# A change to a kernel

A Trainium2 kernel in Tile for eight cores. Each change is traced through the code before it is run; then its result is given, and at the end why.

## The inputs

From the reference program:

~~~python
D_MODEL = 2048
BATCH = 1
SEQ = 256
DEPTH = 1
N_MIXERS = 2
N_META = 16
CONV_WIDTH = 31
HEAD_DIM = 64
N_HEADS = D_MODEL // HEAD_DIM
N_KV_HEADS = N_HEADS // 8
GROUP = N_HEADS // N_KV_HEADS
WINDOW = 128
BLOCK = 128
N_BUCKETS = 32
MAX_DISTANCE = 128
D_FF = ((8 * D_MODEL + 3 * 256 - 1) // (3 * 256)) * 256
QKV_WIDTH = (N_HEADS + 2 * N_KV_HEADS) * HEAD_DIM
RMS_EPS = 1e-6
LN_EPS = 1e-5
NEG_INF = -1e30
kernel_name = 'hybrid_conformer_conv_swa_sink_block'
_drawn_inputs = setup_float32
def setup_float32(seed: int = 0) -> dict:
    key = jax.random.key(0)
    ks = list(jax.random.split(key, 24))
    n_conv = len(range(0, DEPTH, N_MIXERS))
    n_attn = len(range(1, DEPTH, N_MIXERS))
    D, F, H = D_MODEL, D_FF, N_HEADS * HEAD_DIM
    def nrm(k, shape, scale):
        return jax.random.normal(k, shape, jnp.float32) * scale
    def gain(k, shape):
        return 1.0 + nrm(k, shape, 0.02)
    return {
        'x': nrm(ks[0], (BATCH, SEQ, D), 1.0),
        'meta_tokens': nrm(ks[1], (N_META, D), 1.0),
        'rel_bias': nrm(ks[2], (N_BUCKETS, N_HEADS), 0.5),
        'conv_w_in': nrm(ks[3], (n_conv, D, 2 * D), D ** -0.5),
        'conv_b_in': nrm(ks[4], (n_conv, 2 * D), 0.02),
        'conv_w_dw': nrm(ks[5], (n_conv, CONV_WIDTH, D), CONV_WIDTH ** -0.5),
        'conv_b_dw': nrm(ks[6], (n_conv, D), 0.02),
        'conv_ln_g': gain(ks[7], (n_conv, D)),
        'conv_ln_b': nrm(ks[8], (n_conv, D), 0.02),
        'conv_w_out': nrm(ks[9], (n_conv, D, D), D ** -0.5),
        'conv_b_out': nrm(ks[10], (n_conv, D), 0.02),
        'attn_w_qkv': nrm(ks[11], (n_attn, D, QKV_WIDTH), D ** -0.5),
        'attn_b_qkv': nrm(ks[12], (n_attn, QKV_WIDTH), 0.02),
        'attn_sinks': nrm(ks[13], (n_attn, N_HEADS), 0.5),
        'attn_w_o': nrm(ks[14], (n_attn, H, D), H ** -0.5),
        'attn_b_o': nrm(ks[15], (n_attn, D), 0.02),
        'norm_mix_pre': gain(ks[16], (DEPTH, D)),
        'norm_mix_post': gain(ks[17], (DEPTH, D)),
        'norm_ffn_pre': gain(ks[18], (DEPTH, D)),
        'norm_ffn_post': gain(ks[19], (DEPTH, D)),
        'ffn_w_gate': nrm(ks[20], (DEPTH, D, F), D ** -0.5),
        'ffn_w_up': nrm(ks[21], (DEPTH, D, F), D ** -0.5),
        'ffn_w_down': nrm(ks[22], (DEPTH, F, D), F ** -0.5),
    }
def setup_float32(seed=0):
    import zlib
    import numpy as np
    out = dict(_drawn_inputs(seed))
    spreads = {}
    factors = {'conv_b_in': 3.016,
     'conv_ln_g': 2.866,
     'conv_ln_b': 3.44,
     'norm_mix_pre': 3.159,
     'norm_mix_post': 3.411,
     'norm_ffn_pre': 3.412,
     'norm_ffn_post': 17.952,
     'conv_b_dw': 4.245,
     'conv_b_out': 4.488}
    for name, (base, spread) in spreads.items():
        noise = np.random.default_rng([zlib.crc32(name.encode()), seed]).standard_normal(out[name].shape)
        drawn = base * np.exp(spread * noise) if base else spread * noise
        out[name] = jnp.asarray(drawn.astype(out[name].dtype))
    for name, factor in factors.items():
        out[name] = (out[name] * factor).astype(out[name].dtype)
    return out
def setup_inputs():
    return {k: jnp.asarray(v).astype(jnp.bfloat16) for k, v in setup_float32(0).items()}
~~~

## The kernel

This version passes the check below.

~~~python
from concourse import mybir
import concourse.bass as bass
C8 = ("core_a", "core_b", "hbm")
BF = mybir.dt.bfloat16
F32 = mybir.dt.float32
ALU = mybir.AluOpType
ACT = mybir.ActivationFunctionType
AXX = mybir.AxisListType.X
E = mybir.EngineType
D = 2048
KT = 16
OWN = 256
FF = 704
W = 31
RMS_EPS = 1e-6
LN_EPS = 1e-5
PARTS = ((0, 384), (384, FF))
def input_shard_spec():
    return {
        "conv_w_dw": (None, None, C8),
        "conv_b_dw": (None, C8),
        "conv_ln_g": (None, C8),
        "conv_ln_b": (None, C8),
        "conv_w_out": (None, None, C8),
        "conv_b_out": (None, C8),
        "norm_mix_post": (None, C8),
        "norm_ffn_pre": (None, C8),
        "ffn_w_gate": (None, None, C8),
        "ffn_w_up": (None, None, C8),
        "ffn_w_down": (None, C8, None),
    }
def kernel(tc, ins, outs):
    nc = tc.nc
    groups = [list(range(8))]
    with tc.sbuf_pool(name="cst", bufs=1) as cst, tc.sbuf_pool(name="wk", bufs=2) as wk, tc.psum_pool(
        name="pacc", bufs=6
    ) as pacc, tc.psum_pool(name="pt", bufs=2) as pt:
        def sb(name, shape, dt=BF):
            return cst.tile(shape, dt, name=name)
        stg = [sb(f"stg{h}", [128, 8, 2, 6], F32) for h in range(2)]
        actg = [[sb(f"actg{h}{m}", [128, 8, 128]) for m in range(2)] for h in range(2)]
        s1g = [sb(f"s1g{h}", [128, 8], F32) for h in range(2)]
        s2g = [sb(f"s2g{h}", [128, 8], F32) for h in range(2)]
        htg = [[sb(f"htg{h}{m}", [128, 8, 128]) for m in range(2)] for h in range(2)]
        hres = [sb(f"hres{h}", [128, OWN]) for h in range(2)]
        rsa = sb("rsa", [128, 8, OWN])
        rsg = [sb(f"rsg{n}", [128, 512]) for n in range(3)] + [sb(f"rsg{n}", [128, OWN]) for n in (3, 4)]
        fin = [sb(f"fin{h}", [128, 8, OWN]) for h in range(2)]
        xnb = [sb(f"xnb{m}", [128, 8, 128]) for m in range(2)]
        sxg = sb("sxg", [128, 8], F32)
        every = stg + s1g + s2g + hres + fin + xnb + [sxg]
        for h in range(2):
            every += actg[h] + htg[h]
        every += rsg + [rsa]
        idf = sb("idf", [128, 128], F32)
        nc.gpsimd.memset(idf[:], 0.0)
        nc.gpsimd.affine_select(
            out=idf[:], in_=idf[:], compare_op=ALU.not_equal, fill=1.0, base=0,
            pattern=[[-1, 128]], channel_multiplier=1,
        )
        with tc.manual_schedule(engines={E.PE, E.Activation, E.DVE, E.Pool, E.SP}), tc.collective(
            replica_groups=groups, shared_outs=[t[:] for t in every], sems=34
        ) as cc:
            free = iter(cc.sems)
            def send(dst, src, **how):
                s = next(free)
                inc = cc.remote_dma_broadcast_einops(dst, src, remote_sem=s, **how)
                cc.wait_inc(s, inc, acquire=[dst])
            x = ins["x"][0]
            xt = [sb(f"xt{q}", [128, 512]) for q in range(4)]
            xm = sb("xm", [128, OWN])
            cva = sb("cva", [16, 128])
            cvb = sb("cvb", [12, 128])
            wdw = sb("wdw", [W + 1, OWN])
            brow = sb("brow", [128, OWN])
            nc.sync.dma_start(out=cva[:], in_=ins["norm_mix_pre"][0].rearrange("(k p) -> k p", p=128))
            nc.scalar.dma_start(out=xt[0][:], in_=x[0:128, 0:512])
            nc.sync.dma_start(out=xt[1][:], in_=x[0:128, 512:1024])
            nc.scalar.dma_start(out=xm[:], in_=ins["meta_tokens"][:, :].rearrange("t (j c) -> (t j) c", j=8))
            nc.scalar.dma_start(out=xt[2][:], in_=x[0:128, 1024:1536])
            nc.scalar.dma_start(out=xt[3][:], in_=x[0:128, 1536:2048])
            nc.gpsimd.dma_start(out=wdw[0:W, :], in_=ins["conv_w_dw"][0])
            nc.gpsimd.dma_start(out=wdw[W : W + 1, :], in_=ins["conv_b_dw"][:, :])
            for v, i in (("conv_ln_g", 2), ("conv_ln_b", 4), ("norm_ffn_pre", 6)):
                nc.gpsimd.dma_start(out=cvb[i : i + 2, :], in_=ins[v][0].rearrange("(k p) -> k p", p=128))
            pid = nc.sync.partition_id()
            warm = sb("warm", [128, 256])
            nc.vector.memset(warm[:], 1.0)
            act_warm = sb("act_warm", [128, 2], F32)
            nc.vector.memset(act_warm[:], 0.0)
            nhalf = sb("nhalf", [128, 2], F32)
            nc.vector.memset(nhalf[:], -0.5)
            nc.scalar.activation(out=act_warm[:, 0:1], in_=act_warm[:, 1:2], func=ACT.Silu)
            wps = pt.tile([128, 256], F32, name="wps", tag="t")
            def warmup(n):
                for _ in range(n):
                    nc.tensor.matmul(wps[:], lhsT=warm[:, 0:128], rhs=warm[:], start=True, stop=True)
            warmup(9)
            up = sb("up", [128, 2, 30 + 272])
            at = [sb(f"at{h}", [128, 6, 128]) for h in range(2)]
            nc.vector.memset(up[:, :, 0:30], 0.0)
            for h in range(2):
                nc.vector.memset(at[h][64:128, 5, :], 0.0)
            nc.vector.memset(brow[:].bitcast(F32), 0.0)
            idb = sb("idb", [128, 128])
            nc.vector.tensor_copy(idb[:], idf[:])
            mk = sb("mk", [128, 64])
            nc.vector.tensor_tensor(out=mk[:], in0=idf[:, 0:64], in1=idf[:, 64:128], op=ALU.add)
            two = sb("two", [128, 128])
            nc.vector.memset(two[:], 2.0)
            wi = [sb(f"wi{c}", [128, 4, 2, OWN]) for c in range(4)]
            win = ins["conv_w_in"][0].rearrange("(kt p) (h n) -> p kt h n", p=128, h=2)
            bin_ = ins["conv_b_in"][0].rearrange("(h n) -> h n", h=2)
            for c in range(4):
                for h in range(2):
                    nc.sync.dma_start(
                        out=wi[c][:, :, h, :], in_=win[:, 4 * c : 4 * c + 4, h, bass.ds(pid * OWN, OWN)]
                    )
                if c == 1:
                    own = bass.ds(pid * OWN, OWN)
                    for i, src in ((0, bin_[1, own]), (10, bin_[0, own]), (8, ins["norm_mix_pre"][0, own])):
                        nc.sync.dma_start(out=cvb[i : i + 2, :], in_=src.rearrange("(k p) -> k p", p=128))
            xo = [sb(f"xo{h}", [128, OWN]) for h in range(2)]
            nc.sync.dma_start(out=xo[1][:], in_=x[128:256, bass.ds(pid * OWN, OWN)])
            wo = sb("wo", [128, KT, OWN])
            wos = ins["conv_w_out"][0].rearrange("(kt p) n -> p kt n", p=128)
            gmp = sb("gmp", [128, OWN])
            wg = [sb(f"wg{k}", [128, FF]) for k in range(KT)]
            wu = [sb(f"wu{k}", [128, FF]) for k in range(KT)]
            gfp = sb("gfp", [128, OWN])
            wd = sb("wd", [128, 6, D])
            wds = ins["ffn_w_down"][0]
            stream = []
            for c in range(4):
                stream.append((wo[:, 4 * c : 4 * c + 4, :], wos[:, 4 * c : 4 * c + 4, :]))
            stream.append((xo[0][:], x[0:128, bass.ds(pid * OWN, OWN)]))
            stream.append((gmp[:], ins["norm_mix_post"][0:1, :].broadcast_to([128, OWN])))
            for k in range(KT):
                m, r = k // 8, k % 8
                rows = slice(256 * r + 128 * m, 256 * r + 128 * m + 128)
                stream.append((wg[k][:], ins["ffn_w_gate"][0][rows, :]))
                stream.append((wu[k][:], ins["ffn_w_up"][0][rows, :]))
            stream.append((gfp[:], ins["norm_ffn_post"].rearrange("o (g c) -> o g c", g=8).broadcast_to([16, 8, OWN])))
            for n in range(4):
                cs_ = slice(512 * n, 512 * n + 512)
                for k in (0, 2):
                    stream.append(
                        (wd[:, k : k + 2, cs_], wds[128 * k : 128 * k + 256, cs_].rearrange("(k p) n -> p k n", p=128))
                    )
                stream.append((wd[:, 4, cs_], wds[512:640, cs_]))
                stream.append((wd[0:64, 5, cs_], wds[640:FF, cs_]))
            stream = iter(stream)
            def load(n, gate):
                for i in range(n):
                    nxt = next(stream, None)
                    if nxt is None:
                        return
                    d = nc.sync.dma_start(out=nxt[0], in_=nxt[1])
                    if i == 0 and gate is not None:
                        tc.add_manual_dep(
                            d.ins,
                            gate.ins.name,
                            mybir.DependencyInfo(mybir.DependencyClass.Sync, mybir.DependencyReason.DATA),
                            reason="weights after the exchange",
                        )
            def rpow(dst, v):
                nc.gpsimd.tensor_tensor(out=dst, in0=v, in1=nhalf[:, 0:1], op=ALU.pow)
            def mean_eps(src, scale, eps, n):
                v = wk.tile([128, 1], F32, name="v")
                j = wk.tile([128, 8], F32, name="vj")
                nc.vector.tensor_scalar(
                    out=j[:, 0:n], in0=src, scalar1=scale, scalar2=eps, op0=ALU.mult, op1=ALU.add, accum_out=v[:]
                )
                return v
            def affine1(src, scale, eps):
                v = wk.tile([128, 1], F32, name="v1")
                nc.vector.tensor_scalar(out=v[:], in0=src, scalar1=scale, scalar2=eps, op0=ALU.mult, op1=ALU.add)
                return v
            junk_a = sb("junk_a", [128, 512])
            junk_v = sb("junk_v", [128, 512])
            xn = sb("xn", [128, KT, 144])
            gpre = sb("gpre", [128, 16], F32)
            cvt = sb("cvt", [128, 12], F32)
            hbig, lng, lnb, gffn = cvt[:, 0:2], cvt[:, 2:4], cvt[:, 4:6], cvt[:, 6:8]
            gown, bia = cvt[:, 8:10], cvt[:, 10:12]
            dwt = sb("dwt", [128, 2, W + 1])
            dg = [sb(f"dg{m}", [128, W + 1, 64]) for m in range(2)]
            def dg_pool(m, i):
                p = slice(64 * i, 64 * i + 64)
                nc.gpsimd.affine_select(
                    out=dg[m][p], in_=dwt[p, m, :].unsqueeze(2).broadcast_to([64, W + 1, 64]),
                    compare_op=ALU.is_equal, fill=0.0, base=0, pattern=[[0, W + 1], [-1, 64]], channel_multiplier=1,
                )
            def dg_dve(m, lo, hi):
                nc.vector.tensor_tensor(
                    out=dg[m][:, lo:hi], in0=dwt[:, m, lo:hi].unsqueeze(2).broadcast_to([128, hi - lo, 64]),
                    in1=mk[:].unsqueeze(1).broadcast_to([128, hi - lo, 64]), op=ALU.mult,
                )
            sq = sb("sq", [128, 4], F32)
            dgx = [sb(f"dgx{h}", [128, 128]) for h in range(2)]
            def sq_act(q):
                nc.scalar.activation(out=junk_a[:], in_=xt[q][:], func=ACT.Square, accum_out=sq[:, q : q + 1])
            def sq_dve(q):
                nc.vector.scalar_tensor_tensor(
                    out=junk_v[:], in0=xt[q][:], scalar=1.0, in1=xt[q][:],
                    op0=ALU.mult, op1=ALU.mult, accum_out=sq[:, q : q + 1],
                )
            def xpose(q, pool=pt, tag="t"):
                tp = pool.tile([128, 4, 128], BF, name="tp", tag=tag)
                for j in range(4):
                    nc.tensor.transpose(tp[:, j, :], xt[q][:, 128 * j : 128 * j + 128], idb[:])
                return tp
            def evac(q, tp, eng, lo=0, hi=4):
                if eng == "v":
                    nc.vector.tensor_tensor(
                        out=xn[:, 4 * q + lo : 4 * q + hi, 16:144], in0=tp[:, lo:hi, :],
                        in1=gpre[:, 4 * q + lo : 4 * q + hi].unsqueeze(2).broadcast_to([128, hi - lo, 128]),
                        op=ALU.mult,
                    )
                else:
                    for j in range(lo, hi):
                        nc.scalar.activation(
                            out=xn[:, 4 * q + j, 16:144], in_=tp[:, j, :], func=ACT.Copy,
                            scale=gpre[:, 4 * q + j : 4 * q + j + 1],
                        )
            def dwt_t(m):
                dwt_p = pt.tile([128, W + 1], BF, name="dwt_p", tag="t")
                nc.tensor.transpose(dwt_p[:], wdw[:, 128 * m : 128 * m + 128], idb[0 : W + 1, 0 : W + 1])
                nc.vector.tensor_scalar(
                    out=dwt[:, m, :], in0=dwt_p[:], scalar1=0.5, scalar2=None, op0=ALU.mult
                )
            gp_p = pt.tile([128, 16], BF, name="gp_p", tag="t")
            nc.tensor.transpose(gp_p[:], cva[:], idb[0:16, 0:16])
            nc.vector.tensor_copy(gpre[:], gp_p[:])
            t0_ = xpose(0, pacc, "acc")
            evac(0, t0_, "v")
            t1_ = xpose(1, pacc, "acc")
            evac(1, t1_, "a")
            tpm = pt.tile([128, 2, 128], BF, name="tpm", tag="t")
            for m in range(2):
                nc.tensor.transpose(tpm[:, m, :], xm[:, 128 * m : 128 * m + 128], idb[:])
            for m in range(2):
                nc.vector.tensor_tensor(
                    out=xn[:].rearrange("p (j m) t -> p m j t", m=2)[:, m, :, 0:16],
                    in0=tpm[:, m, :].rearrange("p (t j) -> p j t", j=8),
                    in1=gpre[:].rearrange("p (j m) -> p m j", m=2)[:, m, :].unsqueeze(2).broadcast_to([128, 8, 16]),
                    op=ALU.mult,
                )
            t2_ = xpose(2)
            evac(2, t2_, "v")
            wps = pacc.tile([128, 256], F32, name="wps", tag="acc")
            warmup(3)
            dwt_t(0)
            acc = {}
            for q in range(4):
                sq_act(q)
            sm = sb("sm", [128, 1], F32)
            tsm = sb("tsm", [128, 16], F32)
            nc.vector.tensor_reduce(out=tsm[:], in_=idf[:].rearrange("p (t g) -> p t g", g=8), axis=AXX, op=ALU.add)
            same = sb("same", [128, 128], F32)
            nc.vector.tensor_copy(
                same[:].rearrange("p (t g) -> p t g", g=8), tsm[:].unsqueeze(2).broadcast_to([128, 16, 8])
            )
            def s1_alloc(h):
                n = (144, 128)[h]
                acc[h] = [
                    [pacc.tile([128, n], F32, name=f"acc{i}{m}", tag="acc") for m in range(2)] for i in range(2)
                ]
            ORD = (tuple(range(KT)), tuple(range(0, KT, 2)) + tuple(range(1, KT, 2)))
            def s1_mm(h, j, i, m):
                k = ORD[h][j]
                rhs = xn[:, k, :] if h == 0 else xnb[k % 2][:, k // 2, :]
                nc.tensor.matmul(
                    acc[h][i][m][:], lhsT=wi[k // 4][:, k % 4, i, 128 * m : 128 * m + 128],
                    rhs=rhs, start=(j == 0), stop=(j == KT - 1),
                )
            def s1_k(h, js):
                for j in js:
                    for i in range(2):
                        for m in range(2):
                            s1_mm(h, j, i, m)
            def s1_tail(h, js, m):
                for i in (1, 0):
                    for j in js:
                        s1_mm(h, j, i, m)
            NT = (144, 128)
            rb = [sb(f"rb{h}", [128, NT[h]], F32) for h in range(2)]
            gr = [[[sb(f"gr{h}{i}{m}", [128, NT[h]], F32) for m in range(2)] for i in range(2)] for h in range(2)]
            tha = [[[sb(f"tha{h}{i}{m}", [128, NT[h]], F32) for m in range(2)] for i in range(2)] for h in range(2)]
            def glu_scale(h, i, m):
                nc.vector.tensor_tensor(out=gr[h][i][m][:], in0=acc[h][i][m][:], in1=rb[h][:], op=ALU.mult)
            def glu_act(h, i, m):
                if i == 1:
                    nc.scalar.activation(
                        out=tha[h][1][m][:], in_=gr[h][1][m][:], func=ACT.Tanh, bias=hbig[:, m : m + 1], scale=0.5
                    )
                else:
                    nc.scalar.activation(
                        out=tha[h][0][m][:], in_=gr[h][0][m][:], func=ACT.Identity, bias=bia[:, m : m + 1]
                    )
            def glu_part(h, i, m):
                glu_scale(h, i, m)
                glu_act(h, i, m)
            def glu_mul(h, m):
                lo = (30, 174)[h]
                nc.vector.scalar_tensor_tensor(
                    out=up[:, m, lo : lo + NT[h]], in0=tha[h][1][m][:], scalar=1.0, in1=tha[h][0][m][:],
                    op0=ALU.add, op1=ALU.mult,
                )
            cp = {}
            st = [sb(f"st{h}", [128, 2, 6], F32) for h in range(2)]
            def conv(h, m):
                t0 = 16 + 128 * h
                cb = [pacc.tile([128, 128], F32, name=f"cb{i}", tag="acc") for i in range(2)]
                for q in range(16):
                    for i in range(2):
                        p = slice(64 * i, 64 * i + 64)
                        for j in range(2):
                            k = 2 * q + j
                            rhs = up[p, m, t0 + k : t0 + k + 128] if k < W else two[p, :]
                            nc.tensor.matmul(
                                cb[i][64 * j : 64 * j + 64, :], lhsT=dg[m][p, k, :], rhs=rhs,
                                start=(q == 0), stop=(q == 15),
                            )
                return cb
            def conv_ev(h, m, cb):
                ev = [sb(f"ev{h}{m}{i}", [128, 128]) for i in range(2)]
                nc.vector.tensor_copy(ev[0][:], cb[0][:])
                nc.scalar.copy(out=ev[1][:], in_=cb[1][:])
                return ev
            def conv_sum(h, m, ev):
                cp[h, m] = pacc.tile([128, 128], F32, name=f"cp{m}", tag="acc")
                for i in range(2):
                    nc.tensor.matmul(cp[h, m][:, 64 * i : 64 * i + 64], lhsT=ev[i][:], rhs=mk[:], start=True, stop=True)
            def stats(h, m):
                return nc.vector.bn_stats(out=st[h][:, m, :], in_=cp[h, m][:])
            def send_stats(h):
                send(stg[h][:], st[h][:], repeat="R p m j -> S p R m j")
            mvr = {}
            def ln_stats(h):
                mv = sb(f"mv{h}", [128, 2], F32)
                nc.vector.bn_aggr(out=mv[:], in_=stg[h][:])
                v = affine1(mv[:, 1:2], 1.0, LN_EPS)
                rs = sb(f"rs{h}", [128, 1], F32)
                rpow(rs[:], v[:])
                mvr[h] = (mv, rs)
            ys = {}
            def ln_y(h, m):
                mv, rs = mvr[h]
                ys[h, m] = sb(f"y{h}{m}", [128, 128])
                return nc.vector.tensor_scalar(
                    out=ys[h, m][:], in0=cp[h, m][:], scalar1=mv[:, 0:1], scalar2=rs[:],
                    op0=ALU.subtract, op1=ALU.mult,
                )
            def ln_t(h):
                for m in range(2):
                    yp = pt.tile([128, 128], BF, name="yp", tag="t")
                    nc.tensor.transpose(yp[:], ys[h, m][:], idb[:])
                    a = sb(f"a{h}{m}", [128, 128])
                    i = nc.scalar.activation(
                        out=a[:], in_=yp[:], func=ACT.Silu, bias=lnb[:, m : m + 1], scale=lng[:, m : m + 1]
                    )
                    send(actg[h][m][:], a[:], repeat="R p t -> S p R t")
                return i
            po, u2, hb = {}, {}, {}
            def wout_pe(h, m):
                if m == 0:
                    po[h] = pacc.tile([128, OWN], F32, name="po", tag="acc")
                    nc.tensor.matmul(po[h][:], lhsT=warm[:, 0:128], rhs=brow[:], start=True, stop=False)
                for r in range(8):
                    i = nc.tensor.matmul(
                        po[h][:], lhsT=actg[h][m][:, r, :], rhs=wo[:, 2 * r + m, :], start=False,
                        stop=(m == 1 and r == 7),
                    )
                return i
            def wout_post(h):
                j1 = wk.tile([128, OWN], BF, name="j1")
                s1 = sb(f"s1{h}", [128, 1], F32)
                nc.scalar.activation(out=j1[:], in_=po[h][:], func=ACT.Square, accum_out=s1[:])
                send(s1g[h][:], s1[:], repeat="R p o -> S p (R o)")
                u2[h] = sb(f"u2{h}", [128, OWN], F32)
                nc.vector.tensor_tensor(out=u2[h][:], in0=po[h][:], in1=gmp[:], op=ALU.mult)
            r1s = {}
            def h_r1(h):
                v = mean_eps(s1g[h][:], 1.0 / D, RMS_EPS, 8)
                r1s[h] = sb(f"r1{h}", [128, 1], F32)
                rpow(r1s[h][:], v[:])
                hb[h] = sb(f"hb{h}", [128, OWN])
            def h_hb(h, m):
                c = slice(128 * m, 128 * m + 128)
                return nc.vector.scalar_tensor_tensor(
                    out=hb[h][:, c], in0=u2[h][:, c], scalar=r1s[h][:], in1=xo[h][:, c], op0=ALU.mult, op1=ALU.add
                )
            def h_t(h):
                for m in range(2):
                    hp = pt.tile([128, 128], BF, name="hp", tag="t")
                    nc.tensor.transpose(hp[:], hb[h][:, 128 * m : 128 * m + 128], idb[:])
                    hg = sb(f"hg{h}{m}", [128, 128])
                    i = nc.scalar.activation(out=hg[:], in_=hp[:], func=ACT.Copy, scale=gffn[:, m : m + 1])
                    send(htg[h][m][:], hg[:], repeat="R p t -> S p R t")
                return i
            s2 = {}
            def h_rest(h):
                j2 = wk.tile([128, OWN], BF, name="j2")
                s2[h] = sb(f"s2{h}", [128, 1], F32)
                nc.scalar.activation(out=j2[:], in_=hb[h][:], func=ACT.Square, accum_out=s2[h][:])
                send(s2g[h][:], s2[h][:], repeat="R p o -> S p (R o)")
                send(hres[h][:], hb[h][:], rearrange="R (S t) c -> S (t R) c", sizes={"t": 16})
            r2s = {}
            def r2(h):
                v = mean_eps(s2g[h][:], 1.0 / D, RMS_EPS, 8)
                r2s[h] = sb(f"r2{h}", [128, 1], F32)
                rpow(r2s[h][:], v[:])
            pgu = {}
            def gu_mm(h, p, ks):
                lo, hi = PARTS[p]
                if ks[0] == 0:
                    pgu[h, p] = [pacc.tile([128, hi - lo], F32, name=f"pg{j}", tag="acc") for j in range(2)]
                for k in ks:
                    for o, w in zip(pgu[h, p], (wg, wu)):
                        nc.tensor.matmul(
                            o[:], lhsT=htg[h][k // 8][:, k % 8, :], rhs=w[k][:, lo:hi],
                            start=(k == 0), stop=(k == KT - 1),
                        )
            fas = {}
            def gu_act(h, p):
                lo, hi = PARTS[p]
                n = hi - lo
                sg = wk.tile([128, 384], F32, name="sg")
                nc.scalar.activation(out=sg[:, 0:n], in_=pgu[h, p][0][:], func=ACT.Silu, scale=r2s[h][:])
                fas[h, p] = sb(f"fa{h}{p}", [128, n])
                nc.vector.scalar_tensor_tensor(
                    out=fas[h, p][:], in0=pgu[h, p][1][:], scalar=r2s[h][:], in1=sg[:, 0:n],
                    op0=ALU.mult, op1=ALU.mult,
                )
            def gu_t(h, p):
                lo, hi = PARTS[p]
                n = hi - lo
                tp2 = pt.tile([128, 3, 128], BF, name="tp2", tag="t")
                for j in range(3):
                    w_ = min(128, n - 128 * j)
                    nc.tensor.transpose(tp2[0:w_, j, :], fas[h, p][:, 128 * j : 128 * j + w_], idb[:])
                k0, full = lo // 128, n // 128
                nc.vector.tensor_copy(at[h][:, k0 : k0 + full, :], tp2[:, 0:full, :])
                if n % 128:
                    nc.scalar.copy(out=at[h][0 : n % 128, k0 + full, :], in_=tp2[0 : n % 128, full, :])
            dba = sb("dba", [128, D])
            def down_a(n):
                pd = [pacc.tile([128, 256], F32, name=f"pd{i}", tag="acc") for i in range(2)]
                for k in range(6):
                    for i in range(2):
                        nc.tensor.matmul(
                            pd[i][:], lhsT=at[0][:, k, :], rhs=wd[:, k, 512 * n + 256 * i : 512 * n + 256 * i + 256],
                            start=(k == 0), stop=(k == 5),
                        )
                nc.scalar.copy(out=dba[:, 512 * n : 512 * n + 256], in_=pd[0][:])
                nc.vector.tensor_copy(dba[:, 512 * n + 256 : 512 * n + 512], pd[1][:])
            def send_a():
                send(rsa[:], dba[:], rearrange="R (S t) (g c) -> S (t g) R c", sizes={"t": 16, "g": 8})
            def sum_a():
                pf[0] = sb("pfa", [128, OWN], F32)
                nc.vector.tensor_reduce(
                    out=pf[0][:], in_=rsa[:].rearrange("p r c -> p c r"), axis=AXX, op=ALU.add
                )
            def down_b(n):
                pd = [pacc.tile([128, 256], F32, name=f"pd{i}", tag="acc") for i in range(2)]
                for k in range(6):
                    for i in range(2):
                        nc.tensor.matmul(
                            pd[i][:], lhsT=at[1][:, k, :], rhs=wd[:, k, 512 * n + 256 * i : 512 * n + 256 * i + 256],
                            start=(k == 0), stop=(k == 5),
                        )
                db = sb(f"db{n}", [128, 512])
                nc.scalar.copy(out=db[:, 0:256], in_=pd[0][:])
                nc.vector.tensor_copy(db[:, 256:512], pd[1][:])
                send(rsg[n][:], db[:], rearrange="R (S t) c -> S (R t) c", sizes={"t": 16})
            def down_last(i):
                pd = [pacc.tile([128, 128], F32, name=f"pe{j}", tag="acc") for j in range(2)]
                for k in range(6):
                    for j in range(2):
                        c = 1536 + 256 * i + 128 * j
                        nc.tensor.matmul(
                            pd[j][:], lhsT=at[1][:, k, :], rhs=wd[:, k, c : c + 128], start=(k == 0), stop=(k == 5),
                        )
                db = sb(f"dbl{i}", [128, 256])
                nc.scalar.copy(out=db[:, 0:128], in_=pd[0][:])
                nc.vector.tensor_copy(db[:, 128:256], pd[1][:])
                send(rsg[3 + i][:], db[:], rearrange="R (S t) c -> S (R t) c", sizes={"t": 16})
            pf = {}
            def fin_mm(gs):
                if gs[0] == 0:
                    pf[1] = pt.tile([128, OWN], F32, name="pf", tag="t")
                for g in gs:
                    rhs = rsg[g // 2][:, 256 * (g % 2) : 256 * (g % 2) + 256] if g < 6 else rsg[g - 3][:]
                    nc.tensor.matmul(
                        pf[1][:], lhsT=sel[:, g].rearrange("p t g -> p (t g)"), rhs=rhs,
                        start=(g == 0), stop=(g == 7),
                    )
            s3s, fgs = {}, {}
            def fin_sq(h):
                j3 = wk.tile([128, OWN], BF, name="j3")
                s3s[h] = sb(f"s3{h}", [128, 1], F32)
                nc.scalar.activation(out=j3[:], in_=pf[h][:], func=ACT.Square, accum_out=s3s[h][:])
                fgs[h] = sb(f"fg{h}", [128, OWN], F32)
                nc.vector.tensor_tensor(out=fgs[h][:], in0=pf[h][:], in1=gfp[:], op=ALU.mult)
            def fin_end(h):
                ps = pt.tile([128, 1], F32, name="ps", tag="t")
                nc.tensor.matmul(ps[:], lhsT=same[:], rhs=s3s[h][:], start=True, stop=True)
                v = affine1(ps[:], 1.0 / D, RMS_EPS)
                r3 = sb(f"r3{h}", [128, 1], F32)
                rpow(r3[:], v[:])
                fo = sb(f"fo{h}", [128, OWN])
                nc.vector.scalar_tensor_tensor(
                    out=fo[:], in0=fgs[h][:], scalar=r3[:], in1=hres[h][:], op0=ALU.mult, op1=ALU.add
                )
                na = (1, 4)[h]
                for a in range(na):
                    ps_ = slice(128 // na * a, 128 // na * (a + 1))
                    send(fin[h][ps_], fo[ps_], repeat="R p c -> S p R c")
                    if h == 1:
                        fin_store(h, a)
            def fin_store(h, a):
                na = (1, 4)[h]
                eng = (nc.sync, nc.scalar)[a % 2]
                return eng.dma_start(
                    out=outs[0][0, 128 * h : 128 * h + 128, :].rearrange(
                        "(r a t) (g c) -> a (t g) r c", a=na, t=16 // na, g=8
                    )[a],
                    in_=fin[h][128 // na * a : 128 // na * (a + 1)],
                )
            load(3, None)
            s1_alloc(0)
            def sm_meta():
                nc.vector.scalar_tensor_tensor(
                    out=junk_v[:, 0:OWN], in0=xm[:], scalar=1.0, in1=xm[:], op0=ALU.mult, op1=ALU.mult,
                    accum_out=sm[:],
                )
            def s1_c(c, i, ms=(0, 1)):
                for j in range(4 * c, 4 * c + 4):
                    for m in ms:
                        s1_mm(0, j, i, m)
            s1_c(0, 0)
            t3_ = xpose(3)
            evac(3, t3_, "v")
            dwt_t(1)
            dg_pool(0, 0)
            sm_meta()
            s1_c(0, 1)
            nc.scalar.dma_start(out=brow[0:1, :], in_=ins["conv_b_out"][:, :])
            s1_c(1, 0)
            pm = pt.tile([128, 1], F32, name="pm", tag="t")
            nc.tensor.matmul(pm[:], lhsT=same[:], rhs=sm[:], start=True, stop=True)
            v2 = sb("v2", [128, 2], F32)
            r2x = sb("r2x", [128, 2], F32)
            nc.vector.tensor_scalar(
                out=v2[:, 1:2], in0=pm[:], scalar1=1.0 / D, scalar2=RMS_EPS, op0=ALU.mult, op1=ALU.add
            )
            j4 = sb("j4", [128, 4], F32)
            nc.vector.tensor_scalar(
                out=j4[:], in0=sq[:], scalar1=1.0 / D, scalar2=RMS_EPS, op0=ALU.mult, op1=ALU.add,
                accum_out=v2[:, 0:1],
            )
            nc.gpsimd.tensor_tensor(out=r2x[:], in0=v2[:], in1=nhalf[:], op=ALU.pow)
            dg_pool(0, 1)
            dg_dve(1, 0, 16)
            s1_c(1, 1)
            cv_p = pt.tile([128, 12], BF, name="cv_p", tag="t")
            nc.tensor.transpose(cv_p[:], cvb[:], idb[0:12, 0:12])
            nc.vector.tensor_scalar(out=cvt[:, 0:2], in0=cv_p[:, 0:2], scalar1=0.5, scalar2=None, op0=ALU.mult)
            nc.vector.tensor_copy(cvt[:, 2:12], cv_p[:, 2:12])
            zm = sb("zm", [128, 16])
            nc.vector.tensor_scalar(
                out=zm[:], in0=tsm[:], scalar1=r2x[:, 1:2], scalar2=0.125, op0=ALU.mult, op1=ALU.mult
            )
            nc.vector.tensor_scalar(out=dgx[0][:], in0=idb[:], scalar1=r2x[:, 0:1], scalar2=None, op0=ALU.mult)
            dg_dve(1, 16, 32)
            s1_c(2, 0)
            rb_p = pt.tile([128, 144], F32, name="rb_p", tag="t")
            nc.tensor.matmul(rb_p[:, 0:16], lhsT=warm[:, 0:128], rhs=zm[:], start=True, stop=True)
            nc.tensor.matmul(rb_p[:, 16:144], lhsT=warm[:, 0:128], rhs=dgx[0][:], start=True, stop=True)
            nc.scalar.copy(out=rb[0][:], in_=rb_p[:])
            s1_c(2, 1)
            s1_c(3, 0)
            glu_part(0, 0, 0)
            glu_scale(0, 0, 1)
            s1_c(3, 1, (0,))
            glu_part(0, 1, 0)
            glu_act(0, 0, 1)
            s1_c(3, 1, (1,))
            glu_scale(0, 1, 1)
            glu_mul(0, 0)
            glu_act(0, 1, 1)
            glu_mul(0, 1)
            xp = pt.tile([128, 2, 128], BF, name="xp", tag="t")
            for m in range(2):
                nc.tensor.transpose(xp[:, m, :], xo[1][:, 128 * m : 128 * m + 128], idb[:])
            for m in range(2):
                xg = sb(f"xg{m}", [128, 128])
                g = nc.scalar.activation(out=xg[:], in_=xp[:, m, :], func=ACT.Copy, scale=gown[:, m : m + 1])
                send(xnb[m][:], xg[:], repeat="R p t -> S p R t")
            load(3, g)
            sx = sb("sx", [128, 1], F32)
            nc.scalar.activation(out=junk_a[:, 0:OWN], in_=xo[1][:], func=ACT.Square, accum_out=sx[:])
            send(sxg[:], sx[:], repeat="R p o -> S p (R o)")
            cb0 = conv(0, 0)
            cb1 = conv(0, 1)
            ev0 = conv_ev(0, 0, cb0)
            ev1 = conv_ev(0, 1, cb1)
            conv_sum(0, 0, ev0)
            stats(0, 0)
            vx = mean_eps(sxg[:], 1.0 / D, RMS_EPS, 8)
            rx = sb("rx", [128, 1], F32)
            rpow(rx[:], vx[:])
            conv_sum(0, 1, ev1)
            g = stats(0, 1)
            send_stats(0)
            load(3, g)
            s1_alloc(1)
            s1_k(1, range(0, 4))
            nc.vector.tensor_scalar(out=dgx[1][:], in0=idb[:], scalar1=rx[:], scalar2=None, op0=ALU.mult)
            nc.gpsimd.memset(wd[64:128, 5, :].bitcast(F32), 0.0)
            rb_p = pt.tile([128, 128], F32, name="rb_p", tag="t")
            nc.tensor.matmul(rb_p[:], lhsT=warm[:, 0:128], rhs=dgx[1][:], start=True, stop=True)
            nc.scalar.copy(out=rb[1][:], in_=rb_p[:])
            ln_stats(0)
            ln_y(0, 0)
            ln_y(0, 1)
            s1_k(1, range(4, 11))
            g = ln_t(0)
            load(5, g)
            tsel = sb("tsel", [128, 16], F32)
            nc.vector.tensor_reduce(
                out=tsel[:], in_=idf[:].rearrange("p (r t) -> p t r", t=16), axis=AXX, op=ALU.add
            )
            sel = sb("sel", [128, 8, 16, 8])
            nc.gpsimd.memset(sel[:], 0.0)
            for g in range(8):
                nc.gpsimd.tensor_copy(sel[:, g, :, g], tsel[:])
            s1_tail(1, range(11, 16), 0)
            glu_part(1, 1, 0)
            glu_part(1, 0, 0)
            s1_tail(1, range(11, 16), 1)
            glu_part(1, 1, 1)
            glu_mul(1, 0)
            glu_part(1, 0, 1)
            glu_mul(1, 1)
            wout_pe(0, 0)
            g = wout_pe(0, 1)
            wout_post(0)
            load(4, g)
            cb0 = conv(1, 0)
            cb1 = conv(1, 1)
            ev0 = conv_ev(1, 0, cb0)
            ev1 = conv_ev(1, 1, cb1)
            conv_sum(1, 0, ev0)
            stats(1, 0)
            conv_sum(1, 1, ev1)
            g2 = stats(1, 1)
            send_stats(1)
            load(2, g2)
            h_r1(0)
            h_hb(0, 0)
            h_hb(0, 1)
            g = h_t(0)
            load(5, g)
            h_rest(0)
            def gu0(ks):
                for k in ks:
                    for p in range(2):
                        gu_mm(0, p, [k])
            gu0(range(0, 5))
            ln_stats(1)
            ln_y(1, 0)
            ln_y(1, 1)
            g = ln_t(1)
            load(5, g)
            gu0(range(5, 9))
            wout_pe(1, 0)
            g = wout_pe(1, 1)
            wout_post(1)
            load(3, g)
            h_r1(1)
            gu0(range(9, 13))
            h_hb(1, 0)
            h_hb(1, 1)
            g = h_t(1)
            load(100, g)
            h_rest(1)
            r2(0)
            gu0(range(13, 16))
            r2(1)
            gu_act(0, 0)
            gu_act(0, 1)
            gu_mm(1, 0, range(0, 5))
            gu_t(0, 0)
            gu_mm(1, 0, range(5, 9))
            gu_t(0, 1)
            gu_mm(1, 0, range(9, 16))
            gu_act(1, 0)
            gu_mm(1, 1, range(0, 6))
            gu_t(1, 0)
            gu_mm(1, 1, range(6, 16))
            gu_act(1, 1)
            down_a(0)
            gu_t(1, 1)
            down_a(1)
            down_a(2)
            down_a(3)
            send_a()
            down_b(0)
            down_b(1)
            sum_a()
            fin_sq(0)
            down_b(2)
            down_last(0)
            fin_end(0)
            down_last(1)
            fin_store(0, 0)
            fin_mm(range(0, 8))
            fin_sq(1)
            fin_end(1)
~~~

## The check

Each version is built for the chip and then run in the instruction-level simulator with its race detector on. The run must end, and the outputs must be finite and agree with the reference within bounds. A version can fail by a data race, a semaphore race, a deadlock, NaN or inf, wrong values, a read of memory that it has not written, or a refusal by the build. The simulator fills memory that was never written with NaN and refuses most reads of bytes that still belong to an earlier tile. Tile gives a tile its slot at its first write; tiles of one tag take their slots in the order in which the code first writes them, while other ready work may be reordered; a deadlock over slots is found when the kernel is built.

## Change 1, to the kernel above

~~~diff
--- before.py
+++ after.py
@@ -575,21 +575,22 @@
             nc.vector.tensor_scalar(out=dgx[0][:], in0=idb[:], scalar1=r2x[:, 0:1], scalar2=None, op0=ALU.mult)
             dg_dve(1, 16, 32)
             s1_c(2, 0)
+            s1_c(2, 1)
             rb_p = pt.tile([128, 144], F32, name="rb_p", tag="t")
             nc.tensor.matmul(rb_p[:, 0:16], lhsT=warm[:, 0:128], rhs=zm[:], start=True, stop=True)
             nc.tensor.matmul(rb_p[:, 16:144], lhsT=warm[:, 0:128], rhs=dgx[0][:], start=True, stop=True)
             nc.scalar.copy(out=rb[0][:], in_=rb_p[:])
-            s1_c(2, 1)
-            s1_c(3, 0)
-            glu_part(0, 0, 0)
-            glu_scale(0, 0, 1)
-            s1_c(3, 1, (0,))
+            s1_c(3, 1)
             glu_part(0, 1, 0)
-            glu_act(0, 0, 1)
-            s1_c(3, 1, (1,))
-            glu_scale(0, 1, 1)
+            glu_part(0, 1, 1)
+            s1_c(3, 0, (0,))
+            glu_scale(0, 0, 0)
+            nc.gpsimd.tensor_scalar(
+                out=tha[0][0][0][:], in0=gr[0][0][0][:], scalar1=bia[:, 0:1], scalar2=None, op0=ALU.add
+            )
+            s1_c(3, 0, (1,))
+            glu_part(0, 0, 1)
             glu_mul(0, 0)
-            glu_act(0, 1, 1)
             glu_mul(0, 1)
             xp = pt.tile([128, 2, 128], BF, name="xp", tag="t")
             for m in range(2):
@@ -618,7 +619,6 @@
             s1_alloc(1)
             s1_k(1, range(0, 4))
             nc.vector.tensor_scalar(out=dgx[1][:], in0=idb[:], scalar1=rx[:], scalar2=None, op0=ALU.mult)
-            nc.gpsimd.memset(wd[64:128, 5, :].bitcast(F32), 0.0)
             rb_p = pt.tile([128, 128], F32, name="rb_p", tag="t")
             nc.tensor.matmul(rb_p[:], lhsT=warm[:, 0:128], rhs=dgx[1][:], start=True, stop=True)
             nc.scalar.copy(out=rb[1][:], in_=rb_p[:])
@@ -628,6 +628,7 @@
             s1_k(1, range(4, 11))
             g = ln_t(0)
             load(5, g)
+            nc.gpsimd.memset(wd[64:128, 5, :].bitcast(F32), 0.0)
             tsel = sb("tsel", [128, 16], F32)
             nc.vector.tensor_reduce(
                 out=tsel[:], in_=idf[:].rearrange("p (r t) -> p t r", t=16), axis=AXX, op=ALU.add
@@ -649,21 +650,20 @@
             wout_post(0)
             load(4, g)
             cb0 = conv(1, 0)
+            ev0 = conv_ev(1, 0, cb0)
+            h_r1(0)
             cb1 = conv(1, 1)
-            ev0 = conv_ev(1, 0, cb0)
+            h_hb(0, 0)
+            h_hb(0, 1)
+            g = h_t(0)
             ev1 = conv_ev(1, 1, cb1)
             conv_sum(1, 0, ev0)
             stats(1, 0)
             conv_sum(1, 1, ev1)
             g2 = stats(1, 1)
+            h_rest(0)
             send_stats(1)
-            load(2, g2)
-            h_r1(0)
-            h_hb(0, 0)
-            h_hb(0, 1)
-            g = h_t(0)
             load(5, g)
-            h_rest(0)
             def gu0(ks):
                 for k in ks:
                     for p in range(2):
~~~

### Trace

1. The diff, hunk by hunk.
 - Hunk 1a: `s1_c(2, 1)` moves before `rb_p` (pt, tag "t") and the `rb[0]` copy.
 - Hunk 1b: chunk 3 runs half i=1 first, then i=0 per m. The glu order changes. `tha[0][0][0]` is now written by a GpSimd `tensor_scalar` from `gr[0][0][0]` and `bia`.
 - Hunks 2 and 3: the GpSimd memset of `wd[64:128, 5, :]` moves after `ln_t(0)` and `load(5, g)`.
 - Hunk 4: `conv_ev(1, 0, cb0)` and `h_r1(0)` go between the two convs. `h_hb(0, *)` and `h_t(0)` go before `ev1`. `h_rest(0)` goes before `send_stats(1)`. `load(2, g2)` is removed. `load(5, g)` stays, after `send_stats(1)`.

2. Hunk 1, matmul groups. `acc[0][i][m]` are four tiles of tag "acc", one bank each. `start=(j == 0)` falls in `s1_c(0, i)` and `stop=(j == KT - 1)` at j=15 in chunk 3. After the change each (i, m) still sees j=0..15 once: chunks 0 to 2 for both i and m, then `s1_c(3, 1)` with j=12..15 for i=1, and `s1_c(3, 0, (0,))` and `s1_c(3, 0, (1,))` for i=0. Every `glu_scale` follows its own stop: (1,0) and (1,1) after `s1_c(3, 1)`, (0,0) after its m=0 call, (0,1) after its m=1 call. The sums are the same.

3. Hunk 1, operands. `rb[0]` is copied before the first `glu_scale`. `tha[0][1][m]` comes from `glu_part(0, 1, m)`. `tha[0][0][0]` = `gr[0][0][0]` + `bia[:, 0:1]`, the value of Identity with that bias. May GpSimd take these operands? The Trainium skill's PSUM page bars GpSimd from PSUM only; `gr`, `bia` (in `cvt`) and `tha` are all `sb` tiles in SBUF. `bia` is F32 and was written by `nc.vector.tensor_copy(cvt[:, 2:12], ...)`. The data edges from `glu_scale` to the Pool add to `glu_mul(0, 0)` run through named tiles. `glu_part(0, 0, 1)` supplies the last input before `glu_mul(0, 1)`. No value is missing here.

4. The "t" ring around hunk 1 has two slots. `cv_p` is read by two DVE copies before `rb_p` is needed, and `rb_p` is read by the ScalarE copy. The next user is `xp`, after the glu block. Moving four j's of matmuls before `rb_p` adds no allocation, so no slot wait is created.

5. Hunks 2 and 3. Does the memset still precede the users of `wd[64:128, 5]`? The DMA pieces write `wd[0:64, 5, cs_]`, and the first read is `down_a(0)`, near the end. The memset is issued before the first conv of h=1. That ordering holds whatever the load counts are, since the bytes are disjoint from the DMA's.

6. Hunk 4, acc slots, six of them. When `conv(1, 0)` starts, the four `acc[1]` tiles have been read by `glu_scale`, `po[0]` is read by `wout_post(0)`, and the `cp[0, m]` were read by `ln_y`. `conv(1, 0)` takes two, `conv(1, 1)` two, the `cp[1, m]` two more. `ev0` now drains `cb0` earlier than before. No tile needs a slot whose reader stands behind it in code.

7. Hunk 4, inputs. `h_r1(0)` reads `s1g[0]`, sent in `wout_post(0)` above it. `h_hb(0, m)` reads `u2[0]`, `r1s[0]` and `xo[0]`; `h_t(0)` reads `hb[0]` and `gffn`. `xo[0]` is stream item 4, and items 0..5 are in by the second `load(3, g)`. `g = h_t(0)` is not overwritten before `load(5, g)`, because the stats result goes to `g2`. `next(free)` hands out semaphores in the new order identically on every core, with the same number of sends. That part stands.

8. The removed `load(2, g2)` is more than a gate: it consumed two items of `stream`. Is every weight still loaded before the matmul that reads it? Stream numbering: items 0..3 are the `wo` chunks, 4 is `xo[0]`, 5 is `gmp`. Then the loop appends `wg[k]` and `wu[k]`, so `wg[k]` is item 6+2k and `wu[k]` is item 7+2k. Item 38 is `gfp`, followed by 16 `wd` pieces.

9. Running counts in the new code. `load(3, None)` gives 3, after `xg` 6, after `stats(0, 1)` 9, after `ln_t(0)` 14, after `wout_pe(0, 1)` 18, and `load(5, g)` for `h_t(0)` 23.
 - First trip, `gu0(range(0, 5))`: the highest item is `wu[4]` = 15, so 16 are needed and 23 are issued.
 - After `ln_t(1)`, `load(5, g)` gives 28. Middle trip, `gu0(range(5, 9))`: `wu[8]` = item 23, so 24 are needed.
 - After `wout_pe(1, 1)`, `load(3, g)` gives 31, items 0..30. Item 30 is `wg[12]`.
 - Then `h_r1(1)` and `gu0(range(9, 13))`, whose k=12 trip needs `wu[12]` = item 31, that is 32 items. Only 31 have been issued.

10. Cross-check against the version that passes: with the extra 2 the count there is 33 before `gu0(range(9, 13))`, which covers 32 with one to spare. So the removed line carried exactly this margin.

11. Could anything else write `wu[12]` first? The only writer is the stream entry `stream.append((wu[k][:], ...))`, taken by `load`. The next `load` call is `load(100, g)`, after `h_t(1)`, and that stands after `gu0(range(9, 13))` in the code. The reader is in `gu_mm`: `for o, w in zip(pgu[h, p], (wg, wu))` with `rhs=w[k][:, lo:hi]`, so k=12 reads `wu[12][:, 0:384]` and then `[384:704]`. Tile derives dependencies from the order in which accesses are traced, so the later DMA becomes a write after these reads, not their producer. `wu[12]` has its own name in the bufs=1 pool `cst`, so no earlier write filled it. Each core runs the same code.

12. The last trip, `gu0(range(13, 16))`, follows `load(100, g)`, which takes items 31 and up. `wu[13]` to `wu[15]`, `gfp` and `wd` are therefore all written before their reads in code order; only `wu[12]` is missed.

13. Weighing: the two k=12 up-projection matmuls of h=0 read `wu[12]` before any write to it, on every schedule that respects program order. Had the simulator carried on, NaN would flow into `pgu[0, p][1]`, but the unwritten read comes first. Whether the builder catches a tile that has no slot at its first read is not shown on the printed lines. The other hunks trace clean, so the forecast is a read of never-written memory.

Verdict before the run: it reads memory that it has not written, or goes out of bounds (chance of passing: 3 in 100).

### Result

The version read memory that it had not written, or went out of bounds.

~~~text
concourse.bass_interp.WorkerFailure: Worker process crashed during simulation: 1 (exit code 1), 2 (exit code 1), 4 (exit code 1), 5 (exit code 1), 6 (exit code 1), 7 (exit code 1), 8 (exit code 1)
Worker 1 raised RuntimeError: Attempt to read data for sbuf tensor wu12_243 (id: 88) accessed memory that's uninitialized
(The other workers' errors are in this exception's `raised`, and on stderr.)
~~~

## Trying a fix

Steps 9 to 11 found it: the tensor `wu12_243` in worker 1's message is `wu[12]`, stream item 31, while 31 items (0 to 30) precede `gu0(range(9, 13))`. Two more items are restored at `h_t(0)`'s load, where the removed pair stood, so every later count matches the passing kernel.

~~~diff
--- before.py
+++ after.py
@@ -664,5 +664,5 @@
             h_rest(0)
             send_stats(1)
-            load(5, g)
+            load(7, g)
             def gu0(ks):
                 for k in ks:
~~~

Counts become 25 after `h_t(0)`, 30 after `ln_t(1)` and 33 after `wout_pe(1, 1)`, so item 31 is written before its reader with one item to spare. The destinations are separate bufs=1 tiles, and the gate stays an earlier instruction, so no new slot or cycle arises. The remaining risk is a second fault in the reordered GLU, convolution or send code that the missing weight hid. Chance of passing: 90 in 100.

The patched version passed the check.

The run confirms that two more items at this `load` close the unwritten read and that no second fault stops the version; it was not run on a chip. The patch cures the fault: `wu[12]` is now loaded before its reader. It gives up no hunk; the separate gate `g2` stays removed, though its two items return. `load(5, g)` after `wout_post(1)`, in place of `load(3, g)`, would also reach 33. No run tested the other hunks alone.

## Why change 1 failed

The rule is this: each `wg` or `wu` tile is written only by the `load` call that takes its stream entry, and Tile makes a reader wait for that write only if the call stands before the matmul in the code. Before the change, `load(2, g2)` supplied the two items that kept the count ahead of `gu0(range(9, 13))`.

A chip would be harmed by the code's own order, though not run: the h=0 up projection would use whatever bytes the tile held before its weights arrived.

The trace in hindsight. The cause was reached before the run: steps 8, 9 and 11 decide the case, and they hold.

The result settles the doubt left open in step 13: the build let the kernel through, and the read was refused in simulation. Steps 2 to 7 named no second fault, and the patched version, which keeps the hunks of change 1 and alters only this load count, passes.

To carry over. When a change removes or moves a call that draws from a shared iterator of loads, recount the running total before each consumer and compare it with the highest-numbered item that the consumer reads; with items numbered from 0, the total must be larger than that number.
